# A change to a kernel

A Trainium2 kernel in raw Bass. Each change is traced through the code before it is run; then its result is given, and at the end why.

## The inputs

From the reference program:

~~~python
D_MODEL = 1024
BATCH = 1
SEQ = 128
DEPTH = 1
DEC_BATCH = 1
DEC_SEQ = 1024
PAST_LEN = 256
GRID_W = 64
HEAD_DIM = 64
N_HEADS = D_MODEL // HEAD_DIM
N_KV_HEADS = N_HEADS // 4
KV_GROUP = N_HEADS // N_KV_HEADS
ROPE_THETA = 10000.0
Q_BLOCK = 128
R_DK = 128
R_HEADS = D_MODEL // R_DK
R_DV = D_MODEL // R_HEADS
CHUNK = 64
D_FF = 2816
EPS = 1e-6
ATT_W = N_HEADS * HEAD_DIM
KV_W = N_KV_HEADS * HEAD_DIM
REC_K = R_HEADS * R_DK
REC_V = R_HEADS * R_DV
IN_WIDTHS = (ATT_W, KV_W, KV_W, REC_K, REC_K, REC_K, REC_V, REC_V, D_MODEL, D_MODEL)
IN_W = sum(IN_WIDTHS)
IN_SPLITS = tuple(int(s) for s in np.cumsum(IN_WIDTHS)[:-1])
kernel_name = "hybrid_gqa_hgrn2_diffusion_step"
_drawn_inputs = setup_inputs
def setup_inputs(seed: int = 0) -> dict:
    key = jax.random.key(seed)
    ks = jax.random.split(key, 24)
    d = D_MODEL
    def nrm(k, shape, s):
        return jax.random.normal(k, shape, jnp.float32) * s
    return {
        "x_prompt": nrm(ks[0], (BATCH, SEQ, d), 1.0),
        "x_sample": nrm(ks[1], (DEC_BATCH, DEC_SEQ, d), 1.0),
        "c": nrm(ks[2], (DEC_BATCH, d), 1.0),
        "cache_k": nrm(ks[3], (DEC_BATCH, DEPTH, PAST_LEN, N_KV_HEADS, HEAD_DIM), 1.0),
        "cache_v": nrm(ks[4], (DEC_BATCH, DEPTH, PAST_LEN, N_KV_HEADS, HEAD_DIM), 1.0),
        "state_hgrn": nrm(ks[5], (DEC_BATCH, DEPTH, 2, R_HEADS, R_DK, R_DV), 0.5),
        "c_ctx": nrm(ks[6], (d,), 1.0),
        "ada_w": nrm(ks[7], (DEPTH, d, 6 * d), 0.5 * d ** -0.5),
        "ada_b": nrm(ks[8], (DEPTH, 6 * d), 0.02),
        "norm1": 1.0 + nrm(ks[9], (DEPTH, d), 0.02),
        "norm2": 1.0 + nrm(ks[10], (DEPTH, d), 0.02),
        "w_in": nrm(ks[11], (DEPTH, d, IN_W), d ** -0.5),
        "q_norm": 1.0 + nrm(ks[12], (DEPTH, HEAD_DIM), 0.02),
        "k_norm": 1.0 + nrm(ks[13], (DEPTH, HEAD_DIM), 0.02),
        "hgrn_lb_logits": nrm(ks[14], (2, DEPTH + 1, REC_K), 0.1),
        "hgrn_norm": 1.0 + nrm(ks[15], (DEPTH, R_DV), 0.02),
        "w_o": nrm(ks[16], (DEPTH, d, d), d ** -0.5),
        "w_up": nrm(ks[17], (DEPTH, d, 2 * D_FF), d ** -0.5),
        "conv_w": nrm(ks[18], (DEPTH, 3, 2 * D_FF), 3 ** -0.5),
        "conv_b": nrm(ks[19], (DEPTH, 2 * D_FF), 0.02),
        "w_down": nrm(ks[20], (DEPTH, D_FF, d), D_FF ** -0.5),
        "final_norm": 1.0 + nrm(ks[21], (d,), 0.02),
    }
def setup_inputs(seed=0):
    import zlib
    import numpy as np
    out = dict(_drawn_inputs(seed))
    spreads = {}
    factors = {'cache_k': 8.0,
     'cache_v': 8.0,
     'state_hgrn': 8.0,
     'norm1': 2.889,
     'norm2': 8.0,
     'q_norm': 8.0,
     'k_norm': 7.841,
     'hgrn_norm': 8.0,
     'conv_b': 8.0,
     'final_norm': 7.484}
    for name, (base, spread) in spreads.items():
        noise = np.random.default_rng([zlib.crc32(name.encode()), seed]).standard_normal(out[name].shape)
        drawn = base * np.exp(spread * noise) if base else spread * noise
        out[name] = __import__('jax').numpy.asarray(drawn.astype(out[name].dtype))
    for name, factor in factors.items():
        out[name] = (out[name] * factor).astype(out[name].dtype)
    return out
~~~

## The kernel

This version passes the check below. Parts that the changes do not touch are left out, as marked.

~~~python
from contextlib import ExitStack
import concourse.bass as bass
from concourse import mybir
F32 = mybir.dt.float32
F32R = mybir.dt.float32r
BF16 = mybir.dt.bfloat16
ALU = mybir.AluOpType
ACT = mybir.ActivationFunctionType
LN_EXP = "natural_log_exp_and_others"
AX_X = mybir.AxisListType.X
P = 128
D = 1024
KC = D // P
T_CTX, T_LAT = 128, 1024
T = T_CTX + T_LAT
NT = T // P
G = 384
NG = T // G
HEAD = 64
NKV, GQ = 4, 4
# ... lines 21 to 24 left out
RH = 8
D_FF = 2816
FB = D_FF // P
EPS = 1e-6
B_Q, B_K, B_V, B_RQ, B_RFF, B_RFB, B_RI, B_RG, B_ZA, B_ZR = 0, 8, 10, 12, 20, 28, 36, 44, 52, 60
CHAIN2 = 31
RANGES = ((0, T_CTX), (T_CTX, T))
class Chain:
    def __init__(self, eng, sem, base):
        self.eng, self.sem, self.base, self.n = eng, sem, base, 0
# ... lines 35 to 43 left out
def split_groups(g):
    lo, hi = g * G, (g + 1) * G
    return [(max(lo, a), min(hi, b), n) for n, (a, b) in enumerate(RANGES) if max(lo, a) < min(hi, b)]
def build(nc, a, outs):
    y_prompt, y_sample, out_k, out_v, out_state = outs
    rec_dram = nc.dram_tensor("rec_scratch", (RH, P, T), F32, kind="Internal").ap()
    mix_dram = nc.dram_tensor("mix_scratch", (KC, P, T), F32, kind="Internal").ap()
    w_in = a["w_in"][0].rearrange("(k p) (b c) -> b p k c", p=P, c=P)
    w_in64 = a["w_in"][0].rearrange("(k p) (b c) -> b p k c", p=P, c=HEAD)
    w_o = a["w_o"][0].rearrange("(k p) (b c) -> b p k c", p=P, c=P)
    w_up = a["w_up"][0].rearrange("(k p) (b c) -> b p k c", p=P, c=P)
    w_down = a["w_down"][0].rearrange("(f p) (j c) -> f p j c", p=P, c=P)
    with ExitStack() as ctx:
        def sb(name, shape, dt=F32, c=ctx):
# ... lines 58 to 65 stand in the diff
        ones = sb("ones", [P, P])
        VT = sb("vec_t", [P, 112])
        CW = sb("conv_t", [P, 4, 2 * FB])
        MOD = sb("mod", [P, 48, 2])
        A1 = sb("a1", [P, KC, 2])
        A2 = sb("a2", [P, KC, 2])
        lb = sb("lb", [P, 2 * RH])
        lb1 = sb("lb1", [P, 2 * RH])
        lb1n = sb("lb1n", [P, 2 * RH])
# ... lines 75 to 86 stand in the diff
            return ctx.enter_context(nc.sbuf_tensor(name, shape, dt))
        WR, WH, WL = W
        NCOL = 12
        AHEAD = 3
        V1 = sb("v1", [112, P])
        V2 = sb("v2", [88, P])
        V3 = sb("v3", [88, P])
        X = sb("x0", [P, NT, D])
        AW = sb("ada_w", [P, AHEAD, KC, 512])
        MR = sb("mod_rows", [P, 2, 512])
        HF = sb("h_f32", [P, 2, 512])
        junk = sb("junk0", [P, D])
# ... lines 99 to 103 left out
        SS = sb("ss0", [P, NT])
        RS = sb("rs0", [P, NT])
        vps = ctx.enter_context(nc.psum_tensor("vps", [P, 512], F32))
        aps = ctx.enter_context(nc.psum_tensor("ada_ps", [P, 2, 512], F32))
        mps = ctx.enter_context(nc.psum_tensor("mod_ps", [P, 512], F32))
# ... lines 109 to 113 left out
        w_hi, w_split = sem("w0_hi"), sem("w0_split")
# ... lines 115 to 124 left out
        with nc.Block() as block:
            @block.sync
            def _(sp):
                sp.dma_start(ident[:, :], a["c_ident"]).then_inc(const_in, 16)
                row = lambda x: x.rearrange("(r c) -> r c", c=P)
                vecs = [(V1[0:48, :], row(a["ada_b"][0])), (V1[48:56, :], row(a["norm1"][0])),
                        (V1[56:64, :], row(a["norm2"][0])), (V1[64:72, :], row(a["c_ctx"])),
                        (V1[72:80, :], row(a["c"][0])),
                        (V1[80:112, :], a["hgrn_lb_logits"].rearrange("a b (r c) -> (a b r) c", c=P)),
                        (V2[0:44, :], row(a["conv_w"][0, 0])), (V2[44:88, :], row(a["conv_w"][0, 1])),
                        (V3[0:44, :], row(a["conv_w"][0, 2])), (V3[44:88, :], row(a["conv_b"][0])),
                        (rgain[:, :], a["hgrn_norm"][0].rearrange("(p o) -> p o", o=1))]
                for dst, src in vecs:
                    sp.dma_start(dst, src).then_inc(vec_in, 16)
                for c in range(NCOL):
                    if c >= AHEAD:
                        sp.wait_ge(ada_done, c - AHEAD + 1)
                    sp.dma_start(AW[:, c % AHEAD], ada[c]).then_inc(ada_in[c % AHEAD], 16)
                    if c == 9:
                        for u in range(2):
                            sp.dma_start(WR[:, u], w_in[first_units[u]]).then_inc(w_raw_in[u], 16)
                sp.wait_ge(w_split, 1)
                sp.dma_start(WR[:, 0], w_in[first_units[2]]).then_inc(w_raw_in[0], 16)
            @block.gpsimd
            def _(pool):
                for u in range(3):
                    pool.wait_ge(w_raw_in[u % 2], 16 * (u // 2 + 1))
                    nc.gpsimd.tensor_copy(WH[:, u], WR[:, u % 2]).then_inc(w_hi, 1)
                    pool.wait_ge(w_hi, u + 1)
                    nc.gpsimd.tensor_tensor(WL[:, u], WR[:, u % 2], WH[:, u].bitcast(F32), ALU.subtract).then_inc(w_split, 1)
            @block.scalar
            def _(act):
                act.dma_start(X[:, 0, :], a["x_prompt"][0]).then_inc(x_in[0], 16)
                xs = a["x_sample"][0].rearrange("(t p) d -> p t d", p=P)
                for i in range(3):
                    t0 = max(3 * i, 1)
# ... lines 161 to 183 left out
            def _(pe):
# ... lines 185 to 228 left out
            def _(dve):
# ... lines 230 to 261 left out
                def low_part(n):
                    j, (t0, t1, _) = n // 3, GR[n % 3]
                    dve.wait_ge(hi_done, n + 1)
                    nc.vector.tensor_tensor(HL[:, j, t0 * P:t1 * P], HF[:, n % 2, 0:(t1 - t0) * P],
                                            HH[:, j, t0 * P:t1 * P].bitcast(F32), ALU.subtract).then_inc(lo_done, 1)
                for n in range(NX):
                    j, (t0, t1, grp) = n // 3, GR[n % 3]
# ... lines 269 to 271 left out
                    nc.vector.tensor_scalar(HF[:, n % 2, 0:(t1 - t0) * P], xps[:, n % 4, 0:(t1 - t0) * P],
                                            A1[:, j, grp:grp + 1], MOD[:, j, grp:grp + 1], ALU.mult, ALU.add).then_inc(hf_done, 1)
# ... lines 274 to 278 left out
                dve.wait_ge(mod_ok, 3)
                nc.vector.scalar_tensor_tensor(A2[:, :, :], MOD[:, 32:40, :], 1.0, VT[:, 56:64].unsqueeze(2).broadcast_to((P, 8, 2)), ALU.add, ALU.mult).then_inc(mod_ok, 1)
def three_pass(nc, out, w_hi, w_lo, x_hi, x_lo, k, last):
    nc.tensor.matmul(out, w_hi, x_hi, start=(k == 0), stop=False)
    nc.tensor.matmul(out, w_hi, x_lo, start=False, stop=False)
    return nc.tensor.matmul(out, w_lo, x_hi, start=False, stop=last)
def load_qkv(sp, WR, w_in, w_in64, kv, u, done):
    if u < 2:
        sp.dma_start(WR[:, u], w_in[kv * 2 + (B_Q + u)]).then_inc(done, 16)
# ... lines 288 to 294 stand in the diff
        def pb(name, shape):
            return ctx.enter_context(nc.psum_tensor(name, shape, F32))
        WR, WH, WL = W
        S = sb("states", [P, 2, NCH + 1, P])
        TK = sb("keys_values_t", [P, NT, 3, P])
        QD = sb("q_dec", [P, 2, T])
        KD = sb("k_dec", [P, 2, T])
        SIG = sb("sig_f", [P, 2, T])
        RQ, RIT, RG, ZR = sb("rq", [P, T]), sb("ri_t", [P, T]), sb("rg", [P, T]), sb("zr", [P, T])
        OT = sb("rec_out", [P, T])
        GB = sb("log_f", [P, 2, T])
        BB = sb("cum_log_f", [P, T])
# ... lines 307 to 309 left out
        MK = sb("chunk_start", [P, T], BF16)
        EPSB = sb("eps_r", [P, 1])
# ... lines 312 to 316 left out
        raw_in = [sem("r_raw_in0"), sem("r_raw_in1")]
        w_go, w_hi, w_split = sem("r_w_go"), sem("r_w_hi"), sem("r_w_split")
# ... lines 319 to 322 left out
        st = [sem("r_state_f"), sem("r_state_b")]
# ... lines 324 to 329 left out
        UNITS = (B_RQ, B_RFF, B_RFB, B_RI, B_ZR, B_RG)
# ... lines 331 to 341 left out
        with nc.Block() as block:
            @block.sync
            def _(sp):
# ... lines 345 to 379 left out
                for u in range(4):
                    load(1, u)
                with sp.Fori(0, RH - 2) as r:
                    window(r, False)
                window(RH - 2, True)
                store_states(RH - 1)
                store_rec(RH - 1)
                sp.wait_ge(rec_store, 16 * RH + 1)
# ... lines 388 to 393 stand in the diff
                pool.sem_inc(raw_in[1], 16)
                def split(u, n0, raw, used):
                    pool.wait_ge(raw_in[u % 2], raw)
                    pool.wait_ge(proj_done, used)
                    pool.sem_inc(w_go, 1)
                    nc.gpsimd.tensor_copy(WH[:, u % 3], WR[:, u % 2]).then_inc(w_hi, 1)
                    pool.wait_ge(w_hi, n0 + (u + 1))
                    nc.gpsimd.tensor_tensor(WL[:, u % 3], WR[:, u % 2], WH[:, u % 3].bitcast(F32), ALU.subtract).then_inc(w_split, 1)
                def split_unit(r, u):
                    split(u, r * NU, r * 48 + 16 * (u // 2 + 1), r * PG + (NG * (u - 3) + NG + C_PROJ))
                for u in range(3, NU):
                    split_unit(0, u)
                with pool.Fori(1, RH) as r:
                    for u in range(NU):
                        split_unit(r, u)
                for u in range(3):
                    split(u, RH * NU, RH * 48 + (16, 16, 48)[u], RH * PG + NG * (u - 3) + NG + C_PROJ)
            @block.tensor
            def _(pe):
                pe.sem_inc(proj_done, C_PROJ)
                pe.sem_inc(t_done, 1)
                pe.sem_inc(o_done, 1)
# ... lines 416 to 431 left out
                def transposes(r, j):
# ... lines 433 to 441 left out
                    cols = slice(j * P, (j + 1) * P)
# ... lines 443 to 445 left out
                def chunk_states(r, j):
# ... lines 447 to 452 left out
                    for q in range(4):
                        c = FWD[2 * j + q][0] if q < 2 else BWD[2 * j + q - 2][0]
                        rows = slice((c % 2) * CH, (c % 2 + 1) * CH)
                        bank = (kvps, aps)[c % 2]
# ... lines 457 to 459 left out
                def scores(r, j):
# ... lines 461 to 468 left out
                    cols = slice(j * P, (j + 1) * P)
# ... lines 470 to 534 left out
            def _(act):
# ... lines 536 to 555 left out
                def gate_logs(h):
                    nc.scalar.preload_act_table_set(LN_EXP)
                    act.wait_ge(proj_out, h * PG + (NG * U_RFB + NG + C_OUT))
                    for d in range(2):
                        nc.scalar.activation(GB[:, d], SIG[:, d, :], ACT.Ln, bias=lb[:, bass.ds(h + d * RH, 1)],
                                             scale=lb1[:, bass.ds(h + d * RH, 1)]).then_inc(log_f, 1)
# ... lines 562 to 620 left out
            def _(dve):
# ... lines 622 to 705 left out
def phase2(nc, a, sem, W, w_o, HH, HL, ident, w_in, w_in64, rec_dram, mix_dram, out_k, out_v):
    with ExitStack() as ctx:
        def sb(name, shape, dt=F32):
            return ctx.enter_context(nc.sbuf_tensor(name, shape, dt))
        WR, W_HI, W_LO = W
        WX_HI, WX_LO = sb("w2_hi", [P, KC, P], F32R), sb("w2_lo", [P, KC, P], F32R)
        WH = [W_HI[:, 0], W_HI[:, 1], W_HI[:, 2], WX_HI[:, :, :]]
        WL = [W_LO[:, 0], W_LO[:, 1], W_LO[:, 2], WX_LO[:, :, :]]
# ... lines 714 to 731 left out
        SS, RST, NV = sb("qk_ss", [P, 15]), sb("qk_rstd", [P, 15]), sb("qk_newton", [P, 15])
# ... lines 733 to 737 left out
        EPSB = sb("eps_a", [P, 1])
        ps = ctx.enter_context(nc.psum_tensor("att_ps", [P, 8, 512], F32))
        B_S, B_X, B_ST, B_PV, B_PROJ = 0, 2, 3, 6, 6
        raw_in = [sem("a_raw_in0"), sem("a_raw_in1")]
        w_hi, w_split = sem("a_w_hi"), sem("a_w_split")
# ... lines 743 to 752 left out
        ck_in, cv_in, kv_store, const_in, set_ok = sem("a_ck_in"), sem("a_cv_in"), sem("a_kv_store"), sem("a_const_in"), sem("a_set_ok")
# ... lines 754 to 757 left out
        UNITS = [("g", 0, 0, 3), ("g", 0, 1, 0), ("q", 1, 1, 1), ("q", 1, 2, 2), ("q", 1, 0, 0), ("g", 1, 0, 3)]
# ... lines 759 to 785 left out
        PIECE_BANKS = [(0, 1), (0, 1), (0,), (0, 1), (0, 1), (1,)]
# ... lines 787 to 804 left out
        S_BANKS = dict(S_USES)
# ... lines 806 to 812 left out
        with nc.Block() as block:
# ... lines 814 to 883 left out
                def split(m):
                    kind, kv, u, slot = UNITS[m]
                    pool.wait_ge(raw_in[m % 2], LANDED[m])
                    if m == 1 or m == 2 or m == 3:
                        pool.wait_ge(proj_done, NT)
                    elif m == 4:
                        pool.wait_ge(proj_done, NT + 6)
                    elif kind == "q" or kind == "o":
                        pool.wait_ge(x_done, X_AT["t", 1 if kind == "o" else kv - 2, 8] + 1)
                    elif (kind, kv, u) == ("g", 1, 0):
                        pool.wait_ge(proj_done, NT + 6)
                    elif kind == "g" and kv:
                        pool.wait_ge(x_done, X_AT[("g", kv, 2) if u else ("g", kv - 1, 5)] + 1)
                    nc.gpsimd.tensor_copy(WH[slot], WR[:, m % 2]).then_inc(w_hi, 1)
                    pool.wait_ge(w_hi, m + 1)
                    nc.gpsimd.tensor_tensor(WL[slot], WR[:, m % 2], WH[slot].bitcast(F32), ALU.subtract).then_inc(w_split, 1)
# ... lines 900 to 1361 left out
            def _(dve):
# ... lines 1363 to 1401 left out
                def context_max(s):
                    dve.wait_ge(s_done, S_AT["c", s] + 1)
                    bank = ps[:, B_S + S_BANKS["c", s][0], :].rearrange("p (h k) -> p h k", h=GQ)
# ... lines 1405 to 1408 left out
                def row_max(s, p):
                    dve.wait_ge(s_done, S_AT["p", s, p] + 1)
                    if p in (2, 5):
                        bank = ps[:, B_S + PIECE_BANKS[p][0], :].rearrange("p (h k) -> p h k", h=2)
# ... lines 1413 to 1451 left out
                for g in range(3):
# ... lines 1453 to 1455 left out
                    t0 = max(3 * g, 1)
# ... lines 1457 to 1547 left out
def phase3(nc, a, sem, W, w_up, HH, HL, ident, ones, MOD, A2, X1, w_o, mix_dram):
    with ExitStack() as ctx:
        def sb(name, shape, dt=F32):
            return ctx.enter_context(nc.sbuf_tensor(name, shape, dt))
        WR, WH, WL = W
        X = sb("x3", [P, 2, D])
        MS = sb("mix_in", [P, 2, T])
        RS = sb("rs3", [P, T])
        PRE = sb("pre3", [P, 2, T])
        SQ = PRE
        EPSB = sb("eps3", [P, 1])
        ps = ctx.enter_context(nc.psum_tensor("out_ps", [P, 8, 512], F32))
        raw_in = [sem("o_raw_in0"), sem("o_raw_in1")]
        w_go, w_hi, w_split = sem("o_w_go"), sem("o_w_hi"), sem("o_w_split")
# ... lines 1562 to 1567 left out
        pre_ok, hi_ok, lo_ok, set_ok = sem("o_pre_ok"), sem("o_hi_ok"), sem("o_lo_ok"), sem("o_set_ok")
# ... lines 1569 to 1571 left out
        with nc.Block() as block:
            @block.sync
            def _(sp):
                for t in range(NT):
                    if t >= 2:
                        sp.wait_ge(xt_done, 2 * (t - 1))
                    sp.dma_start(X[:, t % 2, :], x_rows(t)).then_inc(x_in[t % 2], 16)
                    if t < KC:
                        if t >= 2:
                            sp.wait_ge(ml, t - 1)
                        sp.dma_start(MS[:, t % 2, :], mix_dram[t]).then_inc(mix_in[t % 2], 16)
                with sp.Fori(1, KC // 2) as i:
                    for u in range(2):
                        sp.wait_ge(w_split, i * 2 + u + 1)
                        sp.dma_start(WR[:, u], w_o[i * 2 + u]).then_inc(raw_in[u], 16)
                for u in range(2):
                    sp.wait_ge(w_split, KC + u + 1)
                    sp.dma_start(WR[:, u], w_up[u * FB]).then_inc(raw_in[u], 16)
            @block.gpsimd
            def _(pool):
                pool.sem_inc(w_split, C_SPLIT + 2)
                pool.sem_inc(w_hi, 2)
                for s in raw_in:
                    pool.sem_inc(s, 16)
                def split(i, u):
                    pool.wait_ge(raw_in[u], i * 16 + 16)
                    pool.wait_ge(proj_done, i * 6 + (NG * (u - 2) + NG + C_PROJ))
                    pool.sem_inc(w_go, 1)
                    nc.gpsimd.tensor_copy(WH[:, u], WR[:, u]).then_inc(w_hi, 1)
                    pool.wait_ge(w_hi, i * 2 + u + 1)
                    nc.gpsimd.tensor_tensor(WL[:, u], WR[:, u], WH[:, u].bitcast(F32), ALU.subtract).then_inc(w_split, 1)
                with pool.Fori(1, KC // 2) as i:
                    for u in range(2):
                        split(i, u)
                for u in range(2):
                    split(KC // 2, u)
            @block.tensor
            def _(pe):
# ... lines 1610 to 1638 left out
            def _(act):
# ... lines 1640 to 1661 left out
            def _(dve):
# ... lines 1663 to 1668 left out
                with dve.Fori(0, KC // 2) as i:
                    for u in range(2):
                        for g in range(NG):
                            n = NG * u + g
                            dve.wait_ge(proj_done, i * 6 + n + 1 + C_PROJ)
                            for t0, t1, grp in split_groups(g):
                                x = X1[:, bass.ds(i * 2 + u, 1), t0:t1].rearrange("p a t -> p (a t)")
                                gate = MOD[:, bass.ds(i * 2 + (16 + u), 1), grp:grp + 1].rearrange("p a t -> p (a t)")
                                m = nc.vector.scalar_tensor_tensor(x, ps[:, n, t0 - g * G:t1 - g * G], gate, x, ALU.mult, ALU.add)
                            m.then_inc(res_ok, 1)
                for g in range(NG):
                    dve.wait_ge(ss_sqrt, g + 1)
                    nc.vector.reciprocal(RS[:, g * G:(g + 1) * G], RS[:, g * G:(g + 1) * G]).then_inc(rs_ok, 1)
                dve.wait_ge(rs_ok, NG)
                def low(j):
                    for grp, (t0, t1) in enumerate(RANGES):
                        dve.wait_ge(hi_ok, 2 * j + grp + 1)
                        nc.vector.scalar_tensor_tensor(HL[:, j, t0:t1], PRE[:, j % 2, t0:t1], MOD[:, 24 + j, grp:grp + 1],
                                                       HH[:, j, t0:t1].bitcast(F32), ALU.add, ALU.subtract).then_inc(lo_ok, 1)
                for j in range(KC):
                    if j >= 2:
                        dve.wait_ge(lo_ok, 2 * (j - 1))
                    for grp, (t0, t1) in enumerate(RANGES):
                        nc.vector.scalar_tensor_tensor(PRE[:, j % 2, t0:t1], X1[:, j, t0:t1], A2[:, j, grp:grp + 1], RS[:, t0:t1],
                                                       ALU.mult, ALU.mult).then_inc(pre_ok, 1)
# ... lines 1694 to 1700 stand in the diff
        W_RAW, WH, WL = W
        WX_RAW = sb("w4_raw", [P, KC, P])
        WR = [W_RAW[:, 0], W_RAW[:, 1], WX_RAW[:, :, :]]
# ... lines 1704 to 1725 stand in the diff
                with sp.Fori(0, FB - 1) as f:
                    load(0, f + 1)
# ... lines 1728 to 1733 stand in the diff
                    pool.sem_inc(s, credit)
                pool.sem_inc(w_hi, 2)
                pool.sem_inc(raw_in[0], 16)
                pool.sem_inc(raw_in[1], 16)
                def split(s, f, n):
                    pool.wait_ge(raw_in[s], f * 16 + 16)
                    if s < 2:
                        pool.wait_ge(up_done, f * 6 + (3 * s - 3 + C_UP))
                    else:
                        pool.wait_ge(dn_done, f * ND + 1)
                    pool.sem_inc(w_go, 1)
                    nc.gpsimd.tensor_copy(WH[:, s], WR[s]).then_inc(w_hi, 1)
                    pool.wait_ge(w_hi, n)
                    nc.gpsimd.tensor_tensor(WL[:, s], WR[s], WH[:, s].bitcast(F32), ALU.subtract).then_inc(w_split[s], 1)
                with pool.Fori(0, FB - 1) as f:
# ... lines 1749 to 1755 stand in the diff
                pe.sem_inc(dn_done, 1)
                def up_part(f):
                    for s in range(2):
                        pe.wait_ge(w_split[s], f + 2)
                        for g in range(NG):
                            n = NG * s + g
                            pe.wait_ge(up_out, f * 6 + (n - RING_UP + 1 + C_UO))
                            for k in range(KC):
# ... lines 1764 to 1769 stand in the diff
                    for j in range(KC):
                        for g in range(NG):
                            n = NG * j + g
                            before = n - RING if n >= RING else max(m for m in range(ND) if m % RING == n) - ND
                            pe.wait_ge(dn_out, f * ND + (before + 1 + C_DN))
# ... lines 1775 to 1788 stand in the diff
                            n = NG * s + g
                            act.wait_ge(up_done, f * 6 + n + 1 + C_UP)
                            cols = slice(g * G, (g + 1) * G)
                            tap = CW[:, 1, bass.ds(f + s * FB, 1)]
                            bias = CW[:, 3, bass.ds(f + s * FB, 1)]
                            nc.scalar.activation(U[:, s, cols], up[:, n % RING_UP, 0:G], ACT.Copy)
                            nc.scalar.activation(C[:, s, cols], up[:, n % RING_UP, 0:G], ACT.Identity, scale=tap, bias=bias).then_inc(up_out, 1)
                        if s == 0:
                            act.wait_ge(taps, f * 8 + 4)
                            nc.scalar.activation(C[:, 0, :], C[:, 0, :], ACT.Silu).then_inc(silu_ok, 1)
# ... lines 1799 to 1806 stand in the diff
                def conv(s, f):
                    dve.wait_ge(up_out, f * 6 + (NG * (s + 1) + C_UO))
                    n = 0
                    for tap, src, dst in ((0, 0, 1), (2, 1, 0)):
                        for t0, t1 in RANGES:
                            w = t1 - t0 - 1
                            if n >= 2:
                                dve.wait_ge(taps, f * 8 + 4 * s + n - 1)
                            c = C[:, s, t0 + dst:t0 + dst + w]
                            nc.vector.scalar_tensor_tensor(c, U[:, s, t0 + src:t0 + src + w], CW[:, tap, bass.ds(f + s * FB, 1)],
                                                           c, ALU.mult, ALU.add).then_inc(taps, 1)
                            n += 1
                def gate(f):
                    dve.wait_ge(silu_ok, f + 1)
                    dve.wait_ge(taps, f * 8 + 8)
                    dve.wait_ge(gl_ok, f + 1)
                    nc.vector.tensor_tensor(GF[:, :], C[:, 0, :], C[:, 1, :], ALU.mult).then_inc(g_ok, 1)
                def low(f):
                    dve.wait_ge(gh_ok, f + 1)
                    nc.vector.tensor_tensor(GL[:, :], GF[:, :], GH[:, :].bitcast(F32), ALU.subtract).then_inc(gl_ok, 1)
                def add_down(f):
                    dve.wait_ge(dn_out, f * ND + C_DN)
                    for j in range(KC):
                        for g in range(NG):
                            n = NG * j + g
                            dve.wait_ge(dn_done, f * ND + n + 2)
                            for t0, t1, grp in split_groups(g):
# ... lines 1834 to 1898 stand in the diff
def shape_constants():
    import numpy as np
    s, t = np.arange(P)[:, None], np.arange(P)[None, :]
    same = s // CH == t // CH
    mask = np.concatenate([same & (s <= t), same & (s >= t)], axis=1).astype(np.float32)
    half, grid_w = HEAD // 2, 64
    inv = (1.0 / (10000.0 ** (np.arange(0, half, 2, dtype=np.float32) / np.float32(half)))).astype(np.float32)
    n = np.arange(T_LAT)
    row, col = (n // grid_w).astype(np.float32)[:, None] * inv, (n % grid_w).astype(np.float32)[:, None] * inv
# ... lines 1908 to 1910 left out
def kernel(**inputs):
# ... lines 1912 to 1918 left out
    for n, v in given.items():
        arrays["in_" + n] = v
        aps[n] = nc.dram_tensor("in_" + n, v.shape, F32, kind="ExternalInput").ap()
    outs = [nc.dram_tensor(f"out_{i}", s, F32, kind="ExternalOutput").ap() for i, s in enumerate(_OUTS)]
# ... lines 1923 to 1925 left out
~~~

## The check

Each version is built for the chip and then run in the instruction-level simulator with its race detector on. The run must end, and the outputs must be finite and agree with the reference within bounds. A version can fail by a data race, a semaphore race, a deadlock, NaN or inf, wrong values, a read of memory that it has not written, or a refusal by the build. The simulator fills memory that was never written with NaN and refuses most reads of bytes that still belong to an earlier tile.

## Change 1, to the kernel above

~~~diff
--- before.py
+++ after.py
@@ -58,8 +58,10 @@
             return c.enter_context(nc.sbuf_tensor(name, shape, dt))
         def pb(name, shape, dt=F32, c=ctx):
             return c.enter_context(nc.psum_tensor(name, shape, dt))
-        def sem(name, c=ctx):
-            return c.enter_context(nc.semaphore(name))
+        sems = []
+        def sem(name):
+            sems.append(nc.alloc_semaphore(name))
+            return sems[-1]
         HH = sb("act_hi", [P, KC, T], F32R)
         HL = sb("act_lo", [P, KC, T], F32R)
         ident = sb("ident", [P, P])
@@ -75,12 +77,14 @@
         rgain = sb("rgain", [P, 1])
         W = (sb("w_raw", [P, 2, KC, P]), sb("w_hi", [P, 3, KC, P], F32R), sb("w_lo", [P, 3, KC, P], F32R))
         phase0(nc, a, sb, pb, sem, W, w_in, (B_RQ, B_RFF, B_RFB), HH, HL, ident, ones, VT, CW, MOD, A1, A2, lb, lb1, lb1n, rgain)
-        phase1(nc, a, sem, W, w_in64, HH, HL, ident, ones, lb, lb1, lb1n, rgain, w_in, rec_dram, out_state)
+        spent = sems[:]
+        phase1(nc, a, sem, W, w_in64, HH, HL, ident, ones, lb, lb1, lb1n, rgain, w_in, rec_dram, out_state, spent)
+        for done in spent:
+            nc.release_semaphore(done)
         phase2(nc, a, sem, W, w_o, HH, HL, ident, w_in, w_in64, rec_dram, mix_dram, out_k, out_v)
         X1 = sb("resid_t", [P, KC, T])
         phase3(nc, a, sem, W, w_up, HH, HL, ident, ones, MOD, A2, X1, w_o, mix_dram)
-        phase4(nc, a, sem, W, HH, HL, MOD, CW, X1, w_up, w_down)
-        phase5(nc, a, sem, ident, X1, y_prompt, y_sample)
+        phase4(nc, a, sem, W, HH, HL, MOD, CW, X1, w_up, w_down, ident, y_prompt, y_sample)
 def phase0(nc, a, sb_, pb_, sem, W, w_in, first_units, HH, HL, ident, ones, VT, CW, MOD, A1, A2, lb, lb1, lb1n, rgain):
     with ExitStack() as ctx:
         def sb(name, shape, dt=F32):
@@ -288,7 +292,7 @@
     else:
         sp.dma_start(WR[:, 0, :, 0:HEAD], w_in64[kv + 2 * B_K]).then_inc(done, 16)
         sp.dma_start(WR[:, 0, :, HEAD:P], w_in64[kv + 2 * B_V]).then_inc(done, 16)
-def phase1(nc, a, sem, W, w_in64, HH, HL, ident, ones, lb, lb1, lb1n, rgain, w_in, rec_dram, out_state):
+def phase1(nc, a, sem, W, w_in64, HH, HL, ident, ones, lb, lb1, lb1n, rgain, w_in, rec_dram, out_state, spent):
     with ExitStack() as ctx:
         def sb(name, shape, dt=F32):
             return ctx.enter_context(nc.sbuf_tensor(name, shape, dt))
@@ -388,6 +392,8 @@
                 sp.wait_ge(st_store, 32 * RH + 1)
             @block.gpsimd
             def _(pool):
+                for done in spent:
+                    pool.sem_clear(done)
                 pool.sem_inc(w_split, C_SPLIT + 3)
                 pool.sem_inc(w_hi, 3)
                 pool.sem_inc(raw_in[0], 32)
@@ -1694,7 +1700,7 @@
                     if j:
                         low(j - 1)
                 low(KC - 1)
-def phase4(nc, a, sem, W, HH, HL, MOD, CW, X1, w_up, w_down):
+def phase4(nc, a, sem, W, HH, HL, MOD, CW, X1, w_up, w_down, ident, y_prompt, y_sample):
     with ExitStack() as ctx:
         def sb(name, shape, dt=F32):
             return ctx.enter_context(nc.sbuf_tensor(name, shape, dt))
@@ -1704,22 +1710,46 @@
         U = sb("up", [P, 2, T])
         C = sb("conv", [P, 2, T])
         GF = sb("gated", [P, T])
-        GH = sb("gated_hi", [P, T], F32R)
-        GL = sb("gated_lo", [P, T], F32R)
+        GH, GL = sb("gated_hi", [P, T], F32R), sb("gated_lo", [P, T], F32R)
+        GH2, GL2 = sb("gated_hi2", [P, T], F32R), sb("gated_lo2", [P, T], F32R)
+        Y = sb("y", [P, 3, D])
+        FN = sb("final_gain", [P, D])
+        SS, RS = sb("ss5", [P, NT]), sb("rs5", [P, NT])
+        EPSB = sb("eps5", [P, 1])
+        ps = ctx.enter_context(nc.psum_tensor("ffn_ps", [P, 8, 512], F32))
         RING_UP, RING = 3, 5
-        up = ctx.enter_context(nc.psum_tensor("up_ps", [P, RING_UP, 512], F32))
-        dn = ctx.enter_context(nc.psum_tensor("down_ps", [P, RING, 512], F32))
+        up, dn = ps[:, 0:RING_UP, :], ps[:, RING_UP:8, :]
         raw_in = [sem(f"f_raw_in{i}") for i in range(3)]
         w_go, w_hi = sem("f_w_go"), sem("f_w_hi")
         w_split = [sem(f"f_w_split{i}") for i in range(3)]
         up_done, up_out, taps = sem("f_up_done"), sem("f_up_out"), sem("f_taps")
         silu_ok, g_ok, gh_ok, gl_ok = sem("f_silu_ok"), sem("f_g_ok"), sem("f_gh_ok"), sem("f_gl_ok")
         dn_done, dn_out = sem("f_dn_done"), sem("f_dn_out")
+        fn_in, yt, sq, yc, root, rs = sem("y_gain_in"), sem("y_t"), sem("y_sq"), sem("y_copy"), sem("y_root"), sem("y_rs")
+        st = [sem(f"y_store{i}") for i in range(3)]
+        eps_ok, ys, yd = sem("y_eps_ok"), sem("y_scaled"), sem("y_copy_last")
         ND = KC * NG
         C_UP, C_UO, C_DN = 6, RING_UP, RING
+        F = FB - 1
+        LAST = [(0, 0), (1, 0), (0, 1), (1, 1), (0, 2), (1, 2)]
+        UG = [0, G + 2, 2 * G + 2, T]
+        Y_DVE = NT - NT // NG
+        def last_taps(g):
+            lo, hi = g * G, (g + 1) * G
+            out = []
+            for tap, shift in ((0, -1), (2, 1)):
+                for r0, r1 in RANGES:
+                    t0, t1 = max(lo, r0 + (shift < 0)), min(hi, r1 - (shift > 0))
+                    if t0 < t1:
+                        out.append((tap, t0, t1, shift))
+            return out
+        TAPS = [len(last_taps(g)) for g in range(NG)]
+        def taps_at(s, g):
+            return 8 * F + sum(2 * TAPS[i] for i in range(g)) + (s + 1) * TAPS[g]
         with nc.Block() as block:
             @block.sync
             def _(sp):
+                sp.dma_start(FN[:, :], a["final_norm"].partition_broadcast(P)).then_inc(fn_in, 16)
                 def load(s, f):
                     sp.wait_ge(w_split[s], f + 1)
                     sp.dma_start(WR[s], (w_up[f], w_up[f + FB], w_down[f])[s]).then_inc(raw_in[s], 16)
@@ -1728,6 +1758,11 @@
                     load(1, f + 1)
                     load(2, f)
                 load(2, FB - 1)
+                for t in range(NT):
+                    sp.wait_ge(yc if t < Y_DVE else yd, t + 1 if t < Y_DVE else t - Y_DVE + 1)
+                    sp.dma_start(y_prompt[0] if t == 0 else y_sample[0, (t - 1) * P:t * P, :], Y[:, t % 3, :]).then_inc(st[t % 3], 16)
+                for i in range(3):
+                    sp.wait_ge(st[i], 16 * (NT // 3))
             @block.gpsimd
             def _(pool):
                 for s, credit in zip(w_split, (2, 2, 1)):
@@ -1749,7 +1784,15 @@
                     split(0, f + 1, f * 3 + 3)
                     split(1, f + 1, f * 3 + 4)
                     split(2, f, f * 3 + 5)
-                split(2, FB - 1, 3 * FB)
+                pool.wait_ge(raw_in[2], 16 * FB)
+                pool.wait_ge(up_done, C_UP + 6 * F + 5)
+                nc.gpsimd.tensor_copy(WH[:, 0], WR[2]).then_inc(w_hi, 1)
+                pool.wait_ge(w_hi, 3 * FB)
+                nc.gpsimd.tensor_tensor(WL[:, 0], WR[2], WH[:, 0].bitcast(F32), ALU.subtract).then_inc(w_split[2], 1)
+                pool.wait_ge(fn_in, 16)
+                for t in range(Y_DVE):
+                    pool.wait_ge(ys, t + 1)
+                    nc.gpsimd.tensor_tensor(Y[:, t % 3, :], Y[:, t % 3, :], FN[:, :], ALU.mult).then_inc(yc, 1)
             @block.tensor
             def _(pe):
                 pe.sem_inc(up_done, C_UP)
@@ -1764,6 +1807,15 @@
                                 m = three_pass(nc, up[:, n % RING_UP, 0:G], WH[:, s, k], WL[:, s, k],
                                                HH[:, k, g * G:(g + 1) * G], HL[:, k, g * G:(g + 1) * G], k, k == KC - 1)
                             m.then_inc(up_done, 1)
+                def up_by_group(f, groups):
+                    for n, (s, g) in enumerate(LAST):
+                        pe.wait_ge(w_split[s], f + 2)
+                        pe.wait_ge(up_out, f * 6 + (n - RING_UP + 1 + C_UO))
+                        c0, c1 = groups[g], groups[g + 1]
+                        for k in range(KC):
+                            m = three_pass(nc, up[:, n % RING_UP, 0:c1 - c0], WH[:, s, k], WL[:, s, k],
+                                           HH[:, k, c0:c1], HL[:, k, c0:c1], k, k == KC - 1)
+                        m.then_inc(up_done, 1)
                 def down_part(f):
                     pe.wait_ge(w_split[2], f + 2)
                     pe.wait_ge(gl_ok, f + 2)
@@ -1775,14 +1827,50 @@
                             three_pass(nc, dn[:, n % RING, 0:G], WH[:, 2, j], WL[:, 2, j],
                                        GH[:, g * G:(g + 1) * G], GL[:, g * G:(g + 1) * G], 0, True).then_inc(dn_done, 1)
                 up_part(0)
-                with pe.Fori(0, FB - 1) as f:
+                with pe.Fori(0, FB - 2) as f:
                     up_part(f + 1)
                     down_part(f)
-                down_part(FB - 1)
+                up_by_group(F, UG)
+                OUT0 = C_DN + ND * (FB - 2)
+                def joint(n, slot, gh, gl, first):
+                    g, j = divmod(n, KC)
+                    bank, cols = ps[:, 4 + n % 4, 0:G], slice(g * G, (g + 1) * G)
+                    nc.tensor.matmul(bank, WH[:, slot, j], gh[:, cols], start=first, stop=False)
+                    nc.tensor.matmul(bank, WH[:, slot, j], gl[:, cols], start=False, stop=False)
+                    return nc.tensor.matmul(bank, WL[:, slot, j], gh[:, cols], start=False, stop=not first)
+                def turn(t):
+                    pe.wait_ge(dn_out, OUT0 + KC * (t // NG + 1))
+                    if t < 2:
+                        pe.wait_ge(up_out, C_UO + 6 * FB)
+                    else:
+                        pe.wait_ge(sq, t - 1)
+                        if t - 2 < Y_DVE:
+                            pe.wait_ge(ys, t - 1)
+                        else:
+                            pe.wait_ge(yd, t - 1 - Y_DVE)
+                    for j in range(KC):
+                        m = nc.tensor.transpose(ps[:, 2 * (t % 2) + j // 4, (j % 4) * P:(j % 4 + 1) * P], X1[:, j, t * P:(t + 1) * P], ident[:, :])
+                    m.then_inc(yt, 1)
+                pe.wait_ge(w_split[2], FB)
+                pe.wait_ge(gl_ok, FB)
+                for n in range(ND + 2):
+                    if n < ND:
+                        pe.wait_ge(dn_out, OUT0 + (n - 3 if n >= 4 else 0))
+                        joint(n, 2, GH, GL, True)
+                    if n >= 2:
+                        if n == 2:
+                            pe.wait_ge(w_split[2], FB + 1)
+                        if (n - 2) % KC == 0:
+                            pe.wait_ge(gl_ok, FB + (n - 2) // KC + 1)
+                        joint(n - 2, 0, GH2, GL2, False).then_inc(dn_done, 1)
+                    if n >= KC and n % KC in (3, 5, 7):
+                        turn(NG * (n // KC - 1) + (n % KC - 3) // 2)
+                for t in range(2 * NG, NT):
+                    turn(t)
             @block.scalar
             def _(act):
                 act.sem_inc(up_out, C_UO)
-                with act.Fori(0, FB) as f:
+                with act.Fori(0, FB - 1) as f:
                     for s in range(2):
                         act.wait_ge(g_ok, f + 1)
                         for g in range(NG):
@@ -1799,8 +1887,52 @@
                     act.wait_ge(g_ok, f + 2)
                     act.wait_ge(dn_done, f * ND + 1)
                     nc.scalar.activation(GH[:, :], GF[:, :], ACT.Copy).then_inc(gh_ok, 1)
+                def last_out(n):
+                    s, g = LAST[n]
+                    act.wait_ge(up_done, F * 6 + n + 1 + C_UP)
+                    w = UG[g + 1] - UG[g]
+                    nc.scalar.activation(U[:, s, UG[g]:UG[g + 1]], up[:, n % RING_UP, 0:w], ACT.Copy)
+                    nc.scalar.activation(C[:, s, UG[g]:UG[g + 1]], up[:, n % RING_UP, 0:w], ACT.Identity,
+                                         scale=CW[:, 1, F + s * FB:F + s * FB + 1], bias=CW[:, 3, F + s * FB:F + s * FB + 1]).then_inc(up_out, 1)
+                def last_silu(g):
+                    act.wait_ge(taps, taps_at(0, g))
+                    c = C[:, 0, g * G:(g + 1) * G]
+                    nc.scalar.activation(c, c, ACT.Silu).then_inc(silu_ok, 1)
+                def last_hi(g):
+                    act.wait_ge(g_ok, FB + g + 1)
+                    cols = slice(g * G, (g + 1) * G)
+                    nc.scalar.activation(GH2[:, cols], GF[:, cols], ACT.Copy).then_inc(gh_ok, 1)
+                act.wait_ge(g_ok, FB)
+                last_out(0)
+                last_out(1)
+                last_silu(0)
+                last_out(2)
+                last_hi(0)
+                last_out(3)
+                last_silu(1)
+                last_out(4)
+                last_hi(1)
+                last_out(5)
+                last_silu(2)
+                last_hi(2)
+                act.wait_ge(eps_ok, 1)
+                act.wait_ge(taps, taps_at(1, NG - 1))
+                for t in range(NT):
+                    pair = ps[:, 2 * (t % 2):2 * (t % 2) + 2, :].rearrange("p a b -> p (a b)")
+                    act.wait_ge(yt, t + 1)
+                    if t >= 2:
+                        act.wait_ge(sq, t - 1)
+                    nc.scalar.activation(U[:, t % 2, 0:D], pair, ACT.Square, accum_out=SS[:, t:t + 1]).then_inc(sq, 1)
+                    act.wait_ge(sq, t + 1)
+                    nc.scalar.activation(RS[:, t:t + 1], SS[:, t:t + 1], ACT.Sqrt, scale=1.0 / D, bias=EPSB[:, 0:1]).then_inc(root, 1)
+                    if t < Y_DVE:
+                        act.wait_ge(rs, t + 1)
+                        if t >= 3:
+                            act.wait_ge(st[t % 3], 16 * (t // 3))
+                        nc.scalar.activation(Y[:, t % 3, :], pair, ACT.Copy, scale=RS[:, t:t + 1]).then_inc(ys, 1)
             @block.vector
             def _(dve):
+                nc.vector.memset(EPSB[:, :], EPS).then_inc(eps_ok, 1)
                 dve.sem_inc(g_ok, 1)
                 dve.sem_inc(gl_ok, 1)
                 dve.sem_inc(dn_out, C_DN)
@@ -1834,65 +1966,66 @@
                                 x = X1[:, j, t0:t1]
                                 m = nc.vector.scalar_tensor_tensor(x, dn[:, n % RING, t0 - g * G:t1 - g * G], MOD[:, 40 + j, grp:grp + 1], x, ALU.mult, ALU.add)
                             m.then_inc(dn_out, 1)
+                def last_conv(s, g):
+                    dve.wait_ge(up_out, C_UO + 6 * F + LAST.index((s, g)) + 1)
+                    for tap, t0, t1, shift in last_taps(g):
+                        if tap == 2:
+                            dve.wait_ge(taps, taps_at(s, g) - TAPS[g] // 2)
+                        c = C[:, s, t0:t1]
+                        nc.vector.scalar_tensor_tensor(c, U[:, s, t0 + shift:t1 + shift], CW[:, tap, F + s * FB:F + s * FB + 1],
+                                                       c, ALU.mult, ALU.add).then_inc(taps, 1)
+                def last_gate(g):
+                    dve.wait_ge(silu_ok, F + g + 1)
+                    dve.wait_ge(taps, taps_at(1, g))
+                    cols = slice(g * G, (g + 1) * G)
+                    nc.vector.tensor_tensor(GF[:, cols], C[:, 0, cols], C[:, 1, cols], ALU.mult).then_inc(g_ok, 1)
+                def last_low(g):
+                    dve.wait_ge(gh_ok, F + g + 1)
+                    cols = slice(g * G, (g + 1) * G)
+                    nc.vector.tensor_tensor(GL2[:, cols], GF[:, cols], GH2[:, cols].bitcast(F32), ALU.subtract).then_inc(gl_ok, 1)
+                def add_joint(n):
+                    g, j = divmod(n, KC)
+                    if n == 0:
+                        dve.wait_ge(dn_out, C_DN + ND * (FB - 2))
+                    dve.wait_ge(dn_done, 1 + ND * (FB - 2) + n + 1)
+                    for t0, t1, grp in split_groups(g):
+                        x = X1[:, j, t0:t1]
+                        m = nc.vector.scalar_tensor_tensor(x, ps[:, 4 + n % 4, t0 - g * G:t1 - g * G], MOD[:, 40 + j, grp:grp + 1], x, ALU.mult, ALU.add)
+                    m.then_inc(dn_out, 1)
+                def inverse(t):
+                    dve.wait_ge(root, t + 1)
+                    nc.vector.reciprocal(RS[:, t:t + 1], RS[:, t:t + 1]).then_inc(rs, 1)
                 conv(0, 0)
                 conv(1, 0)
                 gate(0)
                 low(0)
-                with dve.Fori(0, FB - 1) as f:
+                with dve.Fori(0, FB - 2) as f:
                     conv(0, f + 1)
                     add_down(f)
                     conv(1, f + 1)
                     gate(f + 1)
                     low(f + 1)
-                add_down(FB - 1)
-def phase5(nc, a, sem, ident, X1, y_prompt, y_sample):
-    with ExitStack() as ctx:
-        def sb(name, shape, dt=F32):
-            return ctx.enter_context(nc.sbuf_tensor(name, shape, dt))
-        Y = sb("y", [P, NT, D])
-        junk = sb("junk5", [P, 2, D])
-        FN = sb("final_gain", [P, D])
-        SS, RS = sb("ss5", [P, NT]), sb("rs5", [P, NT])
-        EPSB = sb("eps5", [P, 1])
-        ps = ctx.enter_context(nc.psum_tensor("y_ps", [P, 4, 1024], F32))
-        fn_in, yt, sq, yc, root, rs, st = (sem("y_gain_in"), sem("y_t"), sem("y_sq"), sem("y_copy"), sem("y_root"),
-                                                   sem("y_rs"), sem("y_store"))
-        set_ok = sem("y_set_ok")
-        with nc.Block() as block:
-            @block.sync
-            def _(sp):
-                sp.dma_start(FN[:, :], a["final_norm"].partition_broadcast(P)).then_inc(fn_in, 16)
-                for t in range(NT):
-                    sp.wait_ge(yc, t + 1)
-                    sp.dma_start(y_prompt[0] if t == 0 else y_sample[0, (t - 1) * P:t * P, :], Y[:, t, :]).then_inc(st, 16)
-                sp.wait_ge(st, 16 * NT)
-            @block.tensor
-            def _(pe):
-                for t in range(NT):
-                    if t >= 4:
-                        pe.wait_ge(yc, t - 3)
-                    for j in range(KC):
-                        m = nc.tensor.transpose(ps[:, t % 4, j * P:(j + 1) * P], X1[:, j, t * P:(t + 1) * P], ident[:, :])
-                    m.then_inc(yt, 1)
-            @block.scalar
-            def _(act):
-                act.wait_ge(set_ok, 1)
-                for t in range(NT):
-                    act.wait_ge(yt, t + 1)
-                    if t >= 2:
-                        act.wait_ge(sq, t - 1)
-                    nc.scalar.activation(junk[:, t % 2, :], ps[:, t % 4, :], ACT.Square, accum_out=SS[:, t:t + 1]).then_inc(sq, 1)
-                    act.wait_ge(sq, t + 1)
-                    nc.scalar.activation(RS[:, t:t + 1], SS[:, t:t + 1], ACT.Sqrt, scale=1.0 / D, bias=EPSB[:, 0:1]).then_inc(root, 1)
-            @block.vector
-            def _(dve):
-                nc.vector.memset(EPSB[:, :], EPS).then_inc(set_ok, 1)
+                for g in range(NG):
+                    for s in range(2):
+                        last_conv(s, g)
+                    last_gate(g)
+                    if g == NG - 1:
+                        add_joint(0)
+                    last_low(g)
+                for n in range(1, ND):
+                    add_joint(n)
+                    if n >= KC and n % KC in (4, 6):
+                        inverse(NG * (n // KC - 1) + (n % KC - 4) // 2)
+                    elif n >= 2 * KC and n % KC == 0:
+                        inverse(NG * (n // KC - 1) - 1)
+                inverse(Y_DVE - 1)
                 dve.wait_ge(fn_in, 16)
-                for t in range(NT):
-                    dve.wait_ge(root, t + 1)
-                    nc.vector.reciprocal(RS[:, t:t + 1], RS[:, t:t + 1]).then_inc(rs, 1)
+                for t in range(Y_DVE, NT):
+                    inverse(t)
                     dve.wait_ge(rs, t + 1)
-                    nc.vector.scalar_tensor_tensor(Y[:, t, :], ps[:, t % 4, :], RS[:, t:t + 1], FN[:, :], ALU.mult, ALU.mult).then_inc(yc, 1)
+                    dve.wait_ge(st[t % 3], 16 * (t // 3))
+                    pair = ps[:, 2 * (t % 2):2 * (t % 2) + 2, :].rearrange("p a b -> p (a b)")
+                    nc.vector.scalar_tensor_tensor(Y[:, t % 3, :], pair, RS[:, t:t + 1], FN[:, :], ALU.mult, ALU.mult).then_inc(yd, 1)
 _INS = ["x_prompt", "x_sample", "c", "cache_k", "cache_v", "state_hgrn", "c_ctx", "ada_w", "ada_b", "norm1", "norm2",
         "w_in", "q_norm", "k_norm", "hgrn_lb_logits", "hgrn_norm", "w_o", "w_up", "conv_w", "conv_b", "w_down", "final_norm"]
 _OUTS = [(1, T_CTX, D), (1, T_LAT, D), (1, 1, T_CTX, NKV, HEAD), (1, 1, T_CTX, NKV, HEAD), (1, 1, 2, RH, P, P)]
~~~

### Trace

1. Hunks in order.
 - `build`: `sem` now uses `nc.alloc_semaphore` and records each one; `spent` is the phase 0 list; phase 1 takes it and clears it, `build` releases it; `phase5` goes.
 - `phase1`: new argument, and `pool.sem_clear(done)` first on gpsimd.
 - `phase4` allocations: GH2, GL2, Y (3 slots), FN, SS, RS, EPSB, one 8-bank PSUM tensor, new semaphores.
 - sync: FN load and nine stores. gpsimd: the last w_down goes to slot 0; six gain multiplies.
 - tensor: loop shortened, `up_by_group`, `joint` (banks 4-7), `turn` (banks 0-3).
 - scalar and vector: last f done by group, joined adds, final norm.

2. Do the clears race with phase 0? `spent = sems[:]` is copied before `phase1` allocates, so it holds only phase 0 semaphores. Their waits lie inside the earlier Block. The last printed load there, into `WR[:, 0]`, is awaited at u=2 by `pool.wait_ge(w_raw_in[u % 2], 16 * (u // 2 + 1))`, 32. Reuse can come only in phase 2 or later, at least a further Block later. What a Block does at its end is not printed, but the data handed between phases already rests on it. Some phase 0 waits are left out.

3. Does SBUF hold it? HH+HL 73728, W 32768, X1 36864, the small build tensors 512+512+448+704+384+64+64+192+4=2884: 146244. Phase 4: WX_RAW 4096, U 9216, C 9216, GF 4608, four gated tensors 18432, Y 12288, FN 4096, SS/RS/EPSB 76: 62028. The total is 208272 against about 208 KiB. Phase 1 of the passing code has 109380 plus S 19456 (NCH 18), TK 13824, QD/KD/SIG 27648, four T rows 18432, OT 4608, GB 9216, BB 4608, MK 2304: 209476 before its hidden tensors, which is more. It fits. PSUM is 8 banks, as before.

4. Loop counts, FB=22, F=21. Vector runs `gate(0)` and gate(1..20): `g_ok` 1+21=22, so `act.wait_ge(g_ok, FB)` means that C and U of f=20 are read. Scalar's loop to f=20 asks `dn_done` 20·24+1=481, which down parts 0..19 give. PE does up 0..20, down 0..19. No cycle appears: up(20) does not need down(19), and low(19) feeds down(19).

5. `up_by_group(21)`: `w_split[s]` must reach 23, credit 2 plus 21 splits. `up_out` must reach 126+n+1, which is 3+126+(n-3)+1, the previous user of that bank. Widths 386, 384, 382 are all at most 512. Scalar drains in the same LAST order.

6. Do the convolution edges read columns not yet produced? Group 0 tap 2 reads U up to column 384, and UG[1]=386. Group 1 reads up to 768, and UG[2]=770. Group 2 stops at 1151. Later `last_out` writes begin at 386 or 770 and touch nothing that an earlier group reads or changes. TAPS are 4, 2, 2; `taps_at(0,0)`=8F+4, `taps_at(1,2)`=8F+16. The tap-2 wait `taps_at(s, g) - TAPS[g] // 2` means all tap-0 pieces are done.

7. Is GF overwritten too early? The old `gate` waited on `gl_ok`; `last_gate` does not. Low(20) reads GF on vector, and `last_gate(0)` waits `taps_at(1, 0)`, incremented by a vector instruction after low(20). The Trainium skill states VectorE to be strict FIFO, and the kernel already uses the completion of a later vector operation for earlier ones (one `dn_out` for two pieces). Scalar's read for GH was awaited by low(20). Closed by `dve.wait_ge(taps, taps_at(1, g))`.

8. Scalar/vector order in the last f: out0, out1, silu0 (conv(0,0) needs only out0), out2, hi0 (gate0 needs out1 and silu0), out3, silu1, out4, hi1, out5, silu2, hi2. Each vector wait is met by an earlier scalar step. `silu_ok` is F+g+1 and `gh_ok` F+g+1, right after 21 loop turns each.

9. Slot 0 of WH: `up_done` ≥ 6+126+5 covers n=4, (0,2), the last reader of slot 0. raw_in[2] 352 is 22 loads. `w_hi`: 2+63+1=66=3·FB. `w_split[2]` becomes 23=FB+1, what PE awaits at n=2. The dropped `w_go` increment has no printed waiter.

10. `joint`: trip n makes the first pass of n, with start, and then the second pass of n-2, without start, always in different banks (n and n-2 mod 4). The Trainium skill says that start clears the bits of its own bank only, so the second pass adds. Reuse: at n=4, `dn_out` ≥ OUT0+1, the add of n=0. First uses wait OUT0=5+480, all of the old ring read. Each second pass incs `dn_done`, reaching 481+n+1, which `add_joint` awaits.

11. Could `add_joint(0)`, placed before `last_low(2)`, deadlock? It needs PE trip 2, which needs `gl_ok` 23, from `last_low(0)`. That is earlier. Columns of g=1 need 24 at trip 10, g=2 need 25 at trip 18; last_low(2) follows add_joint(0) at once. No cycle.

12. `turn` runs at trips 11, 13, 15, 19, 21, 23 for t=0..5, then 6..8. t=0 needs `dn_out` OUT0+8. Banks 0-2 are freed by `up_out` 3+132, bank 3 by the OUT0 adds. Turn(2) at trip 15 needs ys 1, so inverse(0), after add 12, whose second pass is trip 14. Turn(3), trip 19: inverse(1) after add 14, trip 16. Turn(4), trip 21: inverse(2) after add 16, trip 18. Turn(5), trip 23: inverse(3) after add 20, trip 22. Turn(6): inverse(4) after add 22. Turn(7): inverse(5). Turn(8): yd 1, sq 7. All are reachable.

13. Do two engines meet in a bank? Scalar reads a pair; for t≥6 vector reads it after `root`, which follows Square. PE rewrites it after both `sq` and `ys` or `yd`. Vector's adds stay in banks 4-7.

14. Y slots: scalar at t=3 waits st[0] 16; vector at t=6 waits 32; end 48. The next DMA on each `st` follows that wait, so one is in flight. Pool multiplies in place after `ys`, store follows `yc`; FN after `fn_in`. Junk in U follows `taps_at(1, 2)`. EPSB is awaited through `eps_ok`. X1 columns of tile t lie in group t//3, finished by the `dn_out` wait.

15. Operand rules: pool touches SBUF only; vector's final operation has one PSUM input; the scalar Copy takes a [P,1] scale. Values: feature block j lands at j·128 through j//4 and j%4, in the old order.

16. No fault found. The riskiest new access is the two-pass accumulation in banks 4-7 while transposes fill banks 0-3; `dn_out, OUT0 + (n - 3 if n >= 4 else 0)` closes it. The residual risk is the semaphore clear and release, which rests on unseen builder code. The forecast is a pass.

Verdict before the run: it passes the check (chance of passing: 84 in 100).

### Result

The version passed the check. It also gave the right result on a Trainium2 chip.

## Why change 1 passed

A near version failed with a semaphore race:

~~~text
SemaphoreRace: Activation (I-15766) waits for semaphore $253 y_store >= 16, which can be met by SP (I-14618) (incremented it to 16) and also by SP (I-14622) (incremented it to 48): on hardware the wait may pass after either.
~~~

From that version to this one (the hunks that bear on the fault; 6 others are left out):

~~~diff
--- before.py
+++ after.py
@@ -1714,12 +1721,12 @@
         up, dn = ps[:, 0:RING_UP, :], ps[:, RING_UP:8, :]
         raw_in = [sem(f"f_raw_in{i}") for i in range(3)]
-        w_hi = sem("f_w_hi")
+        w_go, w_hi = sem("f_w_go"), sem("f_w_hi")
         w_split = [sem(f"f_w_split{i}") for i in range(3)]
         up_done, up_out, taps = sem("f_up_done"), sem("f_up_out"), sem("f_taps")
         silu_ok, g_ok, gh_ok, gl_ok = sem("f_silu_ok"), sem("f_g_ok"), sem("f_gh_ok"), sem("f_gl_ok")
         dn_done, dn_out = sem("f_dn_done"), sem("f_dn_out")
-        fn_in, yt, sq, yc, root, rs, st = (sem("y_gain_in"), sem("y_t"), sem("y_sq"), sem("y_copy"), sem("y_root"),
-                                           sem("y_rs"), sem("y_store"))
-        eps_ok, ys = sem("y_eps_ok"), sem("y_scaled")
+        fn_in, yt, sq, yc, root, rs = sem("y_gain_in"), sem("y_t"), sem("y_sq"), sem("y_copy"), sem("y_root"), sem("y_rs")
+        st = [sem(f"y_store{i}") for i in range(3)]
+        eps_ok, ys, yd = sem("y_eps_ok"), sem("y_scaled"), sem("y_copy_last")
         ND = KC * NG
         C_UP, C_UO, C_DN = 6, RING_UP, RING
@@ -1753,7 +1760,8 @@
                 load(2, FB - 1)
                 for t in range(NT):
-                    sp.wait_ge(yc, t + 1)
-                    sp.dma_start(y_prompt[0] if t == 0 else y_sample[0, (t - 1) * P:t * P, :], Y[:, t % 3, :]).then_inc(st, 16)
-                sp.wait_ge(st, 16 * NT)
+                    sp.wait_ge(yc if t < Y_DVE else yd, t + 1 if t < Y_DVE else t - Y_DVE + 1)
+                    sp.dma_start(y_prompt[0] if t == 0 else y_sample[0, (t - 1) * P:t * P, :], Y[:, t % 3, :]).then_inc(st[t % 3], 16)
+                for i in range(3):
+                    sp.wait_ge(st[i], 16 * (NT // 3))
             @block.gpsimd
             def _(pool):
@@ -1920,5 +1929,5 @@
                         act.wait_ge(rs, t + 1)
                         if t >= 3:
-                            act.wait_ge(st, 16 * (t - 2))
+                            act.wait_ge(st[t % 3], 16 * (t // 3))
                         nc.scalar.activation(Y[:, t % 3, :], pair, ACT.Copy, scale=RS[:, t:t + 1]).then_inc(ys, 1)
             @block.vector
@@ -2015,7 +2024,7 @@
                     inverse(t)
                     dve.wait_ge(rs, t + 1)
-                    dve.wait_ge(st, 16 * (t - 2))
+                    dve.wait_ge(st[t % 3], 16 * (t // 3))
                     pair = ps[:, 2 * (t % 2):2 * (t % 2) + 2, :].rearrange("p a b -> p (a b)")
-                    nc.vector.scalar_tensor_tensor(Y[:, t % 3, :], pair, RS[:, t:t + 1], FN[:, :], ALU.mult, ALU.mult).then_inc(yc, 1)
+                    nc.vector.scalar_tensor_tensor(Y[:, t % 3, :], pair, RS[:, t:t + 1], FN[:, :], ALU.mult, ALU.mult).then_inc(yd, 1)
 _INS = ["x_prompt", "x_sample", "c", "cache_k", "cache_v", "state_hgrn", "c_ctx", "ada_w", "ada_b", "norm1", "norm2",
         "w_in", "q_norm", "k_norm", "hgrn_lb_logits", "hgrn_norm", "w_o", "w_up", "conv_w", "conv_b", "w_down", "final_norm"]
~~~

The most delicate place is the three-slot `Y` ring. Store t reads `Y[:, t % 3, :]`, and tile t+3 overwrites that slot, so its writer must know that store t itself is complete. In the near version all nine stores incremented one `st`. Scalar's first such wait, at t=3, was `act.wait_ge(st, 16 * (t - 2))`, that is 16, while stores 0, 1 and 2 could all be in flight. The message shows this: `y_store >= 16` can be met by SP I-14618 and by SP I-14622, likely stores 0 and 2.

The rule is in the DMA skill page: completion is not FIFO per issuing engine, and DMAs in flight that share a semaphore can fill each other's count, so each in-flight slot needs its own.

Here `st = [sem(f"y_store{i}") for i in range(3)]` gives each slot one. `act.wait_ge(st[t % 3], 16 * (t // 3))` waits for 16 at t=3, 4, 5, and vector's wait asks 32 at t=6, 7, 8. The next store on a given `st` is issued only after `yc` or `yd`, which follows that wait, so one DMA per semaphore is outstanding. Sync's final waits ask 48 on each. Had the shared count passed early, a slot could have been overwritten while its store still read it; that outcome was not run.

The trace in hindsight. The forecast was right. Step 14 decided it: thresholds 16, 32 and 48 recount, and "so one is in flight" is the reason the near version's race is gone. Step 16 ranked the two-pass accumulation riskiest, while the near run failed at the stores. Step 2 rested on left-out phase 0 waits and on what a Block does at its end, and step 3 on an `NCH` of 18 that is not printed. The pass settles, for the checker, the doubt about `sem_clear` and `release_semaphore`, and that the build finds the space; the chip run gave the right result too.

To carry over. When a change turns one buffer per store into a ring, check that every increment that a slot's reuse wait does not count is ordered after that wait or after the increments that it counts, as one DMA outstanding per semaphore ensures; a running total that counts only some of the stores in flight does not say which one finished.
